# A change to a kernel

A Trainium2 kernel in raw Bass. Each change is traced through the code before it is run; then its result is given, and at the end why.

## The inputs

From the reference program:

~~~python
D_MODEL = 1024
BATCH = 1
SEQ = 1024
DEPTH = 1
HEAD_DIM = 64
NSA_HEADS = 8
NSA_KV_HEADS = 2
NSA_GROUP = NSA_HEADS // NSA_KV_HEADS
SB_HEADS = 8
MIX_WIDTH = (NSA_HEADS + SB_HEADS) * HEAD_DIM
ROPE_THETA = 500000.0
ROPE_DIM = HEAD_DIM // 4
CMP_LEN = 32
CMP_STRIDE = 16
CMP_HIDDEN = 256
SEL_LEN = 64
SEL_TOP = 16
SEL_BONUS = 1.0e4
WINDOW = 512
Q_BLOCK = 128
N_GROUPS = 4
EXPERTS_PER_GROUP = 4
N_EXPERTS = N_GROUPS * EXPERTS_PER_GROUP
TOP_K_IN_GROUP = 2
EXPERT_FF = 512
MOE_BLOCK = 128
EPS = 1e-6
NEG = -1e30
N_Q = NSA_HEADS * HEAD_DIM
N_KV = 3 * 2 * NSA_KV_HEADS * HEAD_DIM
N_GATE = NSA_HEADS * 3
N_SB = 3 * SB_HEADS * HEAD_DIM
IN_COLS = N_Q + N_KV + N_GATE + N_SB
kernel_name = "hymba_nsa_stickbreak_hiermoe"
_drawn_inputs = setup_inputs
def setup_inputs(seed: int = 0) -> dict:
    key = jax.random.key(seed)
    ks = jax.random.split(key, 24)
    L, D = DEPTH, D_MODEL
    nrm = lambda k, shape, fan: jax.random.normal(k, shape, jnp.float32) * (fan ** -0.5)
    gain = lambda k, shape: 1.0 + 0.02 * jax.random.normal(k, shape, jnp.float32)
    return {
        "x": jax.random.normal(ks[0], (BATCH, SEQ, D), jnp.float32),
        "positions": jnp.broadcast_to(jnp.arange(SEQ, dtype=jnp.int32), (BATCH, SEQ)),
        "attn_norm_w": gain(ks[1], (L, D)),
        "w_in": nrm(ks[2], (L, D, IN_COLS), D),
        "cmp_pe_k": 0.02 * jax.random.normal(ks[3], (L, CMP_LEN, HEAD_DIM), jnp.float32),
        "cmp_pe_v": 0.02 * jax.random.normal(ks[4], (L, CMP_LEN, HEAD_DIM), jnp.float32),
        "cmp_k_w1": nrm(ks[5], (L, CMP_LEN * HEAD_DIM, CMP_HIDDEN), CMP_LEN * HEAD_DIM),
        "cmp_k_w2": nrm(ks[6], (L, CMP_HIDDEN, HEAD_DIM), CMP_HIDDEN),
        "cmp_v_w1": nrm(ks[7], (L, CMP_LEN * HEAD_DIM, CMP_HIDDEN), CMP_LEN * HEAD_DIM),
        "cmp_v_w2": nrm(ks[8], (L, CMP_HIDDEN, HEAD_DIM), CMP_HIDDEN),
        "nsa_out_norm_w": gain(ks[9], (L, NSA_HEADS * HEAD_DIM)),
        "sb_out_norm_w": gain(ks[10], (L, SB_HEADS * HEAD_DIM)),
        "w_out": nrm(ks[11], (L, MIX_WIDTH, D), MIX_WIDTH),
        "ffn_norm_w": gain(ks[12], (L, D)),
        "router_group_w": nrm(ks[13], (L, D, N_GROUPS), D),
        "router_group_b": 0.01 * jax.random.normal(ks[14], (L, N_GROUPS), jnp.float32),
        "router_expert_w": nrm(ks[15], (L, D, N_EXPERTS), D),
        "router_expert_b": 0.01 * jax.random.normal(ks[16], (L, N_EXPERTS), jnp.float32),
        "w_gate": nrm(ks[17], (L, N_EXPERTS, D, EXPERT_FF), D),
        "w_up": nrm(ks[18], (L, N_EXPERTS, D, EXPERT_FF), D),
        "w_down": nrm(ks[19], (L, N_EXPERTS, EXPERT_FF, D), EXPERT_FF),
        "final_norm_w": gain(ks[20], (D,)),
    }
def setup_inputs(seed=0):
    import zlib
    import numpy as np
    out = dict(_drawn_inputs(seed))
    spreads = {}
    factors = {'cmp_pe_k': 8.0,
     'nsa_out_norm_w': 3.229,
     'sb_out_norm_w': 2.932,
     'ffn_norm_w': 2.705,
     'router_group_b': 5.171,
     'router_expert_b': 8.0,
     'final_norm_w': 2.928}
    for name, (base, spread) in spreads.items():
        noise = np.random.default_rng([zlib.crc32(name.encode()), seed]).standard_normal(out[name].shape)
        drawn = base * np.exp(spread * noise) if base else spread * noise
        out[name] = __import__('jax').numpy.asarray(drawn.astype(out[name].dtype))
    for name, factor in factors.items():
        out[name] = (out[name] * factor).astype(out[name].dtype)
    return out
~~~

## The kernel

This version passes the check below. Parts that the changes do not touch are left out, as marked.

~~~python
from contextlib import ExitStack
import numpy as np
import concourse.bass as bass
# ... lines 4 to 9 stand in the diff
ACT = mybir.ActivationFunctionType
AX_X = mybir.AxisListType.X
P = 128
T = 1024
D = 1024
NT = T // P
ND = D // P
BANK = 512
DH = 64
HALF = DH // 8
NSA_H, KV_G, SB_H = 8, 2, 8
R_G = NSA_H // KV_G
# ... lines 22 to 29 left out
CMP_LEN, CMP_STRIDE, CMP_HID = 32, 16, 256
N_CMP = 64
WIN_TILES = 512 // P
N_EXP, N_GRP, E_PG, FF = 16, 4, 4, 512
NF = FF // P
BLK = 128
MAX_BLK = 2 * T // BLK + N_EXP
ROWS = (MAX_BLK + 1) * BLK
# ... lines 38 to 68 left out
class Link:
    def __init__(self, eng, sem):
        self.eng, self.sem, self.n = eng, sem, 0
    def __call__(self, ins):
        self.n += 1
        ins.then_inc(self.sem, 1)
        self.eng.wait_ge(self.sem, self.n)
    def restart(self):
        self.eng.sem_clear(self.sem)
# ... lines 78 to 90 left out
def view(region, off, *shape):
    n = int(np.prod(shape))
    ap = region[:, off:off + n]
    if len(shape) == 2:
        ap = ap.rearrange("p (a b) -> p a b", b=shape[1])
    if len(shape) == 3:
        ap = ap.rearrange("p (a b c) -> p a b c", b=shape[1], c=shape[2])
    if len(shape) == 4:
        ap = ap.rearrange("p (a b c d) -> p a b c d", b=shape[1], c=shape[2], d=shape[3])
    return ap
KB = 256
def hidden_states(nc, ctx, m, a):
    sem = lambda n: ctx.enter_context(nc.semaphore(n))
    x_in = [sem(f"x_in{j}") for j in range(4)]
    const_in, small_in, x_sq, x_norm, h_tr, h_free, x_rstd, x_ln = map(
        sem, ("const_in", "small_in", "x_sq", "x_norm", "h_tr", "h_free", "x_rstd", "x_ln"))
# ... lines 107 to 112 left out
    ps = m.ps
    freq = cst[:, C_FREQ:C_FREQ + 8]
    with nc.Block() as block:
        @block.sync
        def _(sp):
            sp.dma_start(x[:, 0, :], a.x[0:P, :]).then_inc(x_in[0], 16)
            sp.dma_start(cst, a.cst).then_inc(const_in, 16)
            sp.dma_start(m.ident[:], a.cst[:, C_ID:C_ID + P]).then_inc(const_in, 16)
            with nc.allow_non_contiguous_dma("gain columns, 12 KiB in all"):
                for dst, src in ((m.w_attn, a.attn_norm_w), (m.w_ffn, a.ffn_norm_w)):
                    sp.dma_start(dst[:], src.rearrange("(c p) -> p c", p=P)).then_inc(small_in, 16)
# ... lines 124 to 126 left out
            for j in range(1, 4):
                sp.dma_start(x[:, j, :], a.x[j * P:(j + 1) * P, :]).then_inc(x_in[j], 16)
            for j in range(4):
                sp.wait_ge(h_tr, 2 * j + 2)
                sp.dma_start(x[:, j, :], a.x[(4 + j) * P:(5 + j) * P, :]).then_inc(x_in[j], 16)
            for g in range(2):
                sp.dma_start(m.w_ring[:, g, :, :], a.w_in_rows[:, :, m.groups[g]:m.groups[g] + BANK]).then_inc(m.w_loaded[g], 16)
            with nc.allow_non_contiguous_dma("the gate columns, 96 bytes a row"):
                sp.dma_start(m.w_gates[:], a.w_in_rows[:, :, COL_GATE:COL_GATE + N_GATE]).then_inc(m.w_gates_loaded, 16)
                sp.dma_start(m.w_router[:, :, 0:N_GRP], a.router_group_w.rearrange("(c p) n -> p c n", p=P)).then_inc(m.router_in, 16)
                sp.dma_start(m.w_router[:, :, N_GRP:N_GRP + N_EXP], a.router_expert_w.rearrange("(c p) n -> p c n", p=P)).then_inc(m.router_in, 16)
                sp.dma_start(m.b_router[:, 0:N_GRP], a.router_group_b.partition_broadcast(P)).then_inc(m.router_in, 16)
                sp.dma_start(m.b_router[:, N_GRP:N_GRP + N_EXP], a.router_expert_b.partition_broadcast(P)).then_inc(m.router_in, 16)
        @block.scalar
        def _(act):
# ... lines 142 to 144 left out
            with act.Fori(0, 2) as it:
                for j in range(4):
                    act.wait_ge(x_in[j], it * 16 + 16)
# ... lines 148 to 151 left out
                    table_rsqrt(act, m, x_ln, it * 4 + j + 1, m.rstd[:, j:j + 1], m.stat[:, j:j + 1], D).then_inc(x_rstd, 1)
        @block.vector
        def _(dve):
# ... lines 155 to 191 left out
            with dve.Fori(0, 2) as it:
                link.restart()
                for j in range(4):
# ... lines 195 to 197 left out
                    for half in range(2):
                        dve.wait_ge(h_tr, it * 8 + 2 * j + half + 1)
# ... lines 200 to 204 left out
        def _(pe):
            pe.sem_inc(h_free, 2)
            pe.wait_ge(const_in, 32)
            with pe.Fori(0, 2) as it:
                for j in range(4):
                    pe.wait_ge(x_norm, it * 4 + j + 2)
                    for half in range(2):
# ... lines 212 to 214 left out
                        ins.then_inc(h_tr, 1)
def projections(nc, ctx, m, a):
    sem = lambda n: ctx.enter_context(nc.semaphore(n))
# ... lines 218 to 223 left out
    ps = m.ps
    NB = 4
    stage = view(m.S, 0, 4, BANK)
    rows = view(m.S, 4 * BANK, 2, BANK)
# ... lines 228 to 234 left out
    with nc.Block() as block:
        @block.sync
        def _(sp):
            sp.wait_ge(mm, NT)
            sp.dma_start(m.w_ring[:, 0, :, :], a.w_in_rows[:, :, COL_SBV:COL_SBV + BANK]).then_inc(m.w_loaded[0], 16)
# ... lines 240 to 248 left out
            with sp.Fori(0, LOOPC // 2) as it:
                for j in range(2):
# ... lines 251 to 254 left out
                    with sp.If(it < LOOPC // 2 - 1):
                        sp.wait_ge(mm, N_ROW + it * 4 + 2 * j + 2)
                        sp.dma_start(chunk[:, j], a.w_in_rows[:, :, bass.ds(COL_SBQ + (it * 2 + j + 2) * P, P)]).then_inc(chunk_in[j], 16)
        @block.tensor
        def _(pe):
            def product(n, t, w):
                if n >= NB:
                    pe.wait_ge(mm_free, n - NB + 1)
                for c in range(ND):
                    ins = pe.matmul(ps[:, n % NB, :], m.hT[:, c, t * P:(t + 1) * P], w[:, c, :], start=c == 0, stop=c == ND - 1)
                ins.then_inc(mm, 1)
# ... lines 266 to 312 left out
        def _(act):
            for t in range(NT):
# ... lines 315 to 317 left out
                act.activation(rows[:, t % 2], ps[:, t % NB, :], ACT.Copy).then_inc(mm_free, 1)
            for t in range(NT):
# ... lines 320 to 322 left out
                act.activation(rows[:, n % 2], ps[:, n % NB, :], ACT.Copy).then_inc(rot_in, 1)
                act.activation(m.vsw[:, t, :, :], ps[:, n % NB, :].rearrange("p (w v c) -> p w v c", w=2, v=2)[:, :, 1, :],
                               ACT.Copy).then_inc(mm_free, 1)
            act.wait_ge(gate_mm, 1)
            act.activation(m.gates[:].rearrange("p a b -> p (a b)"), ps[:, 6, 0:NT * N_GATE], ACT.Exp, scale=-1.0).then_inc(gate_exp, 1)
            for t in range(NT):
# ... lines 329 to 332 left out
                act.activation(stage[:, t % 4], ps[:, n % NB, :], ACT.Copy).then_inc(mm_free, 1)
            with act.Fori(0, LOOPC // 2) as it:
                for n in range(4):
                    act.wait_ge(mm, it * 4 + N_ROW + n + 1)
                    act.wait_ge(stored[n], it * 16 + 32)
                    act.activation(stage[:, n], ps[:, n, :], ACT.Copy).then_inc(mm_free, 1)
            for g in range(KV_G):
                for half in range(2):
                    n = N_ROW + N_LOOP + 2 * g + half
                    act.wait_ge(mm, n + 1)
                    act.activation(m.ckv[:, g, half * BANK:(half + 1) * BANK], ps[:, n % NB, :], ACT.Copy).then_inc(mm_free, 1)
# ... lines 344 to 386 left out
class Count:
    def __init__(self, sem, steps, credit=0):
        self.sem, self.credit = sem, credit
        self.upto = [0]
        for s in steps:
            self.upto.append(self.upto[-1] + s)
        self.total = self.upto[-1]
# ... lines 394 to 400 left out
def stick_breaking(nc, ctx, m, a):
    sem = lambda n: ctx.enter_context(nc.semaphore(n))
# ... lines 403 to 428 left out
    ps = m.ps
# ... lines 430 to 435 left out
    def cols(span):
        h, b0, b1, at = span
# ... lines 438 to 440 left out
    with nc.Block() as block:
# ... lines 442 to 462 left out
        def _(pe):
            pe.sem_inc(trans.sem, trans.credit)
            pe.sem_inc(summed.sem, summed.credit)
            def score(it, n):
# ... lines 467 to 470 left out
                for span in spans:
                    h, b0, b1, at = span
# ... lines 473 to 478 left out
            def transpose(it, n):
                pe.wait_ge(prob.sem, prob.after(it, n))
                pe.wait_ge(moved.sem, moved.after(it, n - 2))
                for c in range(width[n] // P):
                    ins = pe.transpose(ps[:, 4 + n % 2, c * P:(c + 1) * P], C[:, n % 4, c * P:(c + 1) * P], m.ident[:])
                ins.then_inc(trans.sem, 1)
            def weigh(it, n):
# ... lines 486 to 490 left out
                for span in spans:
                    h, b0, b1, at = span
# ... lines 493 to 535 left out
        def _(dve):
# ... lines 537 to 541 left out
            def exponent(it, n):
# ... lines 543 to 547 left out
                for x, span in enumerate(spans):
                    h, b0, b1, at = span
# ... lines 550 to 568 left out
def compression(nc, ctx, m, a):
    sem = lambda n: ctx.enter_context(nc.semaphore(n))
    pe_t, pe_c, blocks, hid, hexp, hsilu, fin, clink = map(
        sem, ("cmp_pe_t", "cmp_pe_c", "cmp_blocks", "cmp_hid", "cmp_exp", "cmp_silu", "cmp_fin", "cmp_link"))
    ps = m.ps
# ... lines 574 to 578 left out
    with nc.Block() as block:
        @block.tensor
        def _(pe):
# ... lines 582 to 584 left out
            for kv in range(2):
                lo = kv * DH
# ... lines 587 to 600 left out
        def _(dve):
# ... lines 602 to 606 left out
            for g in range(KV_G):
                src = m.ckv[:, g].rearrange("p (n l) -> p l n", l=CMP_STRIDE)
# ... lines 609 to 612 left out
            for kv in range(2):
                for c in range(2):
# ... lines 615 to 621 left out
                    else:
                        dst = hv[:, c]
# ... lines 624 to 638 left out
def native_sparse(nc, ctx, m, a):
    sem = lambda n: ctx.enter_context(nc.semaphore(n))
# ... lines 641 to 648 left out
    blocks = [b1 - b0 for _, _, _, b0, b1 in items]
    one = [1] * N
    two = [int(b > 4) for b in blocks]
    first, users, owner, at = [], [], [-1] * 4, 0
    for n in range(N):
        nb = 1 + two[n]
        if at + nb > 4:
            at = 0
# ... lines 657 to 659 left out
        at = (at + nb) % 4
# ... lines 661 to 672 left out
    ps = m.ps
# ... lines 674 to 676 left out
    gate = view(m.S, 3 * T + 4 * N_CMP, NT, 3 * R_G)
# ... lines 678 to 686 left out
    with nc.Block() as block:
        @block.sync
        def _(sp):
            sp.dma_start(m.w_out, a.w_out.rearrange("(c p) n -> p c n", p=P)).then_inc(m.w_out_in, 16)
            sp.wait_ge(zeroed, 2)
            with sp.Fori(0, KV_G) as g:
                sp.wait_ge(summed.sem, g * N + summed.credit)
                sp.dma_start(q, m.qT[:, bass.ds(g * 2, 2), :]).then_inc(loaded, 16)
                for group, mine in ((0, g < 1), (1, g > 0)):
                    with sp.If(mine):
                        for up in range(2):
                            for kind in range(2):
                                sp.dma_start(keys[up * DH:(up + 1) * DH, kind, up], m.kT[group * DH:(group + 1) * DH, kind, :]).then_inc(loaded, 16)
                for b in range(2):
                    sp.dma_start(v[:, b], m.vsw[:, :, b, bass.ds(g * DH, DH)]).then_inc(loaded, 16)
# ... lines 702 to 706 left out
                sp.dma_start(gate, m.gates[:, :, bass.ds(g * 3 * R_G, 3 * R_G)]).then_inc(loaded, 16)
        LOADS = 16 * 12
        @block.tensor
        def _(pe):
            for c in (transA, transB, summed):
                pe.sem_inc(c.sem, c.credit)
            def score(it, n):
                kind, i, h, b0, b1 = items[n]
# ... lines 715 to 736 left out
            def transpose(it, n):
                pe.wait_ge(prob.sem, prob.after(it, n))
                for half, t in ((0, transA), (1, transB))[0:1 + two[n]]:
                    g = turns.index((n, half))
                    for use, mv in ((0, movedA), (1, movedB)):
                        if g < 2:
                            pe.wait_ge(mv.sem, mv.after(it, -1))
                        elif turns[g - 2][1] == use:
                            pe.wait_ge(mv.sem, mv.after(it, turns[g - 2][0]))
                    for c in range(4 * half, min(4 * half + 4, blocks[n])):
                        ins = pe.transpose(ps[:, bank_of(n, half), (c - 4 * half) * P:(c - 4 * half + 1) * P],
                                           Pr[:, n % 4, c * P:(c + 1) * P], m.ident[:])
                    ins.then_inc(t.sem, 1)
            def weigh(it, n):
                kind, i, h, b0, b1 = items[n]
# ... lines 752 to 772 left out
        def _(act):
            act.sem_inc(prob.sem, prob.credit)
            act.sem_inc(movedA.sem, movedA.credit)
            with act.Fori(0, KV_G) as it:
                for s in range(N + LAG_T):
                    if s < N:
                        kind = items[s][0]
# ... lines 780 to 789 left out
                    if s >= LAG_T:
# ... lines 791 to 794 left out
                        act.activation(PT[:, n % 2, 0:w], ps[:, bank_of(n, 0), 0:w], ACT.Copy).then_inc(movedA.sem, 1)
        @block.vector
        def _(dve):
            dve.memset(kc.rearrange("p a b -> p (a b)"), 0.0).then_inc(zeroed, 1)
            dve.memset(vc.rearrange("p a b -> p (a b)"), 0.0).then_inc(zeroed, 1)
            dve.sem_inc(added.sem, added.credit)
            dve.sem_inc(movedB.sem, movedB.credit)
            link = Link(dve, dlink)
            def shift_of(it, n):
                kind = items[n][0]
                dve.wait_ge(scores.sem, scores.after(it, n))
                dve.wait_ge(prob.sem, prob.after(it, n - 4))
                if kind == "cmp":
# ... lines 808 to 812 left out
                    dve.tensor_tensor(p, s, mx[:, n % 4, 0:R_G].unsqueeze(2).broadcast_to([P, R_G, N_CMP]),
                                      ALU.subtract).then_inc(shift.sem, 1)
# ... lines 815 to 824 left out
            def add(it, n):
                kind, i, h, _, _ = items[n]
# ... lines 827 to 857 left out
def mix_and_route(nc, ctx, m, a):
    sem = lambda n: ctx.enter_context(nc.semaphore(n))
    U = 4
    one = [1] * U
    x_in = [sem(f"res_in{j}") for j in range(2)]
    o_sq = Count(sem("mix_sq"), one)
    o_norm = Count(sem("mix_norm"), one, 3)
    o_tr = Count(sem("mix_tr"), [2] * U, 5)
    oT_in = Count(sem("mix_oT"), [2] * U, 2)
# ... lines 867 to 870 left out
    h_tr = Count(sem("ffn_tr"), [2] * U, 5)
    hT_in = Count(sem("ffn_hT"), [2] * U, 2)
# ... lines 873 to 877 left out
    ps = m.ps
    xt, oT, hr = view(m.V, 0, 2, D), view(m.V, 2 * D, 2, ND, P), view(m.V, 4 * D, 2, D)
    hT, junk = view(m.S, 0, 2, ND, P), view(m.S, 2 * D, D)
# ... lines 881 to 883 left out
    with nc.Block() as block:
        @block.sync
        def _(sp):
            sp.sem_inc(stored[0], 16)
            sp.sem_inc(stored[1], 16)
            sp.dma_start(m.list_d.rearrange("(p n) o -> p (n o)", p=P), m.zero_i[:]).then_inc(m.list_zero, 16)
            with sp.Fori(0, NT // U) as it:
                for n in range(U + 2):
                    if n < U:
                        sp.wait_ge(x1_done.sem, x1_done.after(it, n - 2))
                        sp.dma_start(xt[:, n % 2], a.x[bass.ds((it * U + n) * P, P), :]).then_inc(x_in[n % 2], 16)
                    if n >= 2:
                        k = n - 2
                        sp.wait_ge(h_norm.sem, h_norm.after(it, k))
                        sp.dma_start(m.h_d[bass.ds((it * U + k) * P, P), :], hr[:, k % 2]).then_inc(stored[k % 2], 16)
# ... lines 899 to 924 left out
        def _(dve):
            for c in (o_norm, oT_in, x1_done, h_norm, hT_in, logit_in):
                dve.sem_inc(c.sem, c.credit)
            link = Link(dve, dlink)
            def gain(it, n, tr, done, w, dst, bank, used):
                dve.wait_ge(used.sem, used.after(it, n - 2))
                for half in range(2):
                    dve.wait_ge(tr.sem, tr.after(it, n) - 1 + half)
                    dve.tensor_tensor(dst[:, n % 2, 4 * half:4 * half + 4, :], ps[:, bank + half, :].rearrange("p (c n) -> p c n", n=P),
                                      w[:, 4 * half:4 * half + 4].unsqueeze(2).broadcast_to([P, 4, P]), ALU.mult).then_inc(done.sem, 1)
            with dve.Fori(0, NT // U) as it:
                link.restart()
                for s in range(U + 2):
# ... lines 938 to 947 left out
                    if 1 <= s <= U:
# ... lines 949 to 951 left out
                        dve.wait_ge(x_in[n % 2], it * 16 * (U // 2) + 16 * (n // 2) + 16)
# ... lines 953 to 956 left out
                        dve.wait_ge(stored[n % 2], it * 16 * (U // 2) + 16 * (n // 2) + 16)
                        dve.wait_ge(h_tr.sem, h_tr.after(it, n - 2))
# ... lines 959 to 968 left out
        def _(pe):
            for c in (o_tr, proj, h_tr, logit):
                pe.sem_inc(c.sem, c.credit)
            pe.wait_ge(m.w_out_in, 16)
            pe.wait_ge(m.router_in, 64)
            with pe.Fori(0, NT // U) as it:
                for s in range(U + 2):
# ... lines 976 to 992 left out
                    if s >= 2:
                        n = s - 2
                        pe.wait_ge(h_norm.sem, h_norm.after(it, n))
                        for half in range(2):
# ... lines 997 to 1000 left out
                            ins.then_inc(h_tr.sem, 1)
# ... lines 1002 to 1006 left out
def route(nc, ctx, m, a):
    sem = lambda n: ctx.enter_context(nc.semaphore(n))
    link_s, dif, ex_s, hot, rank, table, listed = map(
        sem, ("route_link", "route_dif", "route_exp", "route_hot", "route_rank", "route_table", "route_listed"))
    ps = m.ps
# ... lines 1012 to 1016 left out
    sel, H1, H2, dst, pick = (r16(k) for k in range(5))
    cnt, nb, end, start = (m.S[:, 1280 + 16 * k:1296 + 16 * k] for k in range(4))
# ... lines 1019 to 1025 left out
    with nc.Block() as block:
        @block.vector
        def _(dve):
# ... lines 1029 to 1036 left out
            dve.tensor_tensor(df, gl, over4(gmax), ALU.subtract).then_inc(dif, 1)
# ... lines 1038 to 1043 left out
            dve.tensor_tensor(ex, m2, m1, ALU.subtract).then_inc(dif, 1)
# ... lines 1045 to 1064 left out
            d16 = dst.rearrange("p t g e -> p t (g e)")
            link(dve.tensor_tensor(d16, ps[:, 0, 0:NT * N_EXP].rearrange("p (t e) -> p t e", e=N_EXP),
                                   start.unsqueeze(1).broadcast_to([P, NT, N_EXP]), ALU.add))
            for k, hot_ in enumerate((H1, H2)):
                link(dve.tensor_tensor(pick, hot_, dst, ALU.mult))
# ... lines 1070 to 1072 left out
            dve.tensor_copy(m.blocks[:, 0:N_EXP], nb)
            dve.tensor_copy(m.blocks[:, N_EXP:2 * N_EXP], end).then_inc(table, 1)
# ... lines 1075 to 1081 left out
        def _(pe):
            pe.wait_ge(hot, 1)
            for t in range(NT):
                for u in range(t + 1):
                    pe.matmul(ps[:, 0, t * N_EXP:(t + 1) * N_EXP], m.tri[:] if u == t else m.ones_b[:], m.hot[:, u, :],
                              start=u == 0, stop=u == t)
            for t in range(NT):
                ins = pe.matmul(ps[:, 1, 0:N_EXP], m.ones_b[:], m.hot[:, t, :], start=t == 0, stop=t == NT - 1)
            ins.then_inc(rank, 1)
        @block.gpsimd
        def _(pool):
            pool.wait_ge(m.list_zero, 16)
            pool.wait_ge(table, 1)
            for k in range(2):
                for t in range(NT):
                    pool.indirect_dma_start(m.list_d, bass.IndirectOffsetOnAxis(ap=m.dest[:, k, t:t + 1], axis=0),
# ... lines 1098 to 1136 stand in the diff
            for j in range(2):
                pool.wait_ge(m.h_stored[j], 80)
            n = blocks_in_all(pool)
            with pool.Fori(0, n + 1) as b:
                pool.sem_clear(idx_s)
                pool.wait_ge(x_tr, b + 1)
                pool.tensor_copy(m.row_now[:], m.row_tok[:, bass.ds(b, 1)]).then_inc(idx_s, 1)
                pool.wait_ge(idx_s, 1)
                pool.indirect_dma_start(xg, None, m.h_d, bass.IndirectOffsetOnAxis(ap=m.row_now[:], axis=0)).then_inc(gathered, 16)
                pool.wait_ge(gathered, b * 16 + 16)
        @block.tensor
# ... lines 1148 to 1230 stand in the diff
    gathered = [sem("end_g0"), sem("end_g1")]
    idx_s = sem("end_idx")
    added = Count(sem("end_added"), one, 3)
    sq = Count(sem("end_sq"), one)
    done = Count(sem("end_done"), one, 3)
    stored = [sem("out_stored0"), sem("out_stored1")]
    aln, dlink, wf = sem("end_ln"), sem("end_dlink"), sem("end_wf")
    y = view(m.X, 0, 2, 2, D)
    acc, junk, w = view(m.X, 4 * D, 2, D), view(m.X, 6 * D, D), view(m.X, 7 * D, D)
    o = view(m.Y, 0, 2, D)
    st = view(m.S, 0, 2, 8)
    with nc.Block() as block:
        @block.gpsimd
        def _(pool):
            n = pool.value_load(m.blocks[0:1, 2 * N_EXP - 1:2 * N_EXP], min_val=N_EXP, max_val=MAX_BLK)
            unused = pool.value_load(m.blocks[0:1, 3 * N_EXP:3 * N_EXP + 1], min_val=1, max_val=MAX_BLK + 1 - N_EXP)
# ... lines 1247 to 1253 stand in the diff
                        pool.tensor_copy(m.dest_now[:, s, k:k + 1], m.dest[:, k, bass.ds(it * 2 + s, 1)]).then_inc(idx_s, 1)
                        pool.wait_ge(idx_s, 2 * s + k + 1)
                        pool.indirect_dma_start(y[:, s, k], None, m.y_d, bass.IndirectOffsetOnAxis(ap=m.dest_now[:, s, k:k + 1], axis=0)).then_inc(gathered[s], 16)
        @block.vector
        def _(dve):
            dve.sem_inc(added.sem, added.credit)
            dve.sem_inc(done.sem, done.credit)
            link = Link(dve, dlink)
            dve.wait_ge(wf, 16)
            with dve.Fori(0, NT // 2) as it:
                link.restart()
                for s in range(2):
                    t = it * 2 + s
                    dve.wait_ge(gathered[s], it * 32 + 32)
                    x1 = m.x1[:, bass.ds(t, 1), :].rearrange("p a b -> p (a b)")
                    wt = [m.weight[:, k, bass.ds(t, 1)] for k in range(2)]
# ... lines 1270 to 1273 left out
                    newton_rsqrt(dve, link, st[:, s, 4:5], st[:, s, 0:1], D)
# ... lines 1275 to 1278 left out
        def _(act):
            act.preload_act_table_set("natural_log_exp_and_others")
            link = Link(act, aln)
            with act.Fori(0, NT // 2) as it:
# ... lines 1283 to 1291 left out
        def _(sp):
            for s in range(2):
                sp.sem_inc(stored[s], 16)
            sp.dma_start(w, a.final_norm_w.partition_broadcast(P)).then_inc(wf, 16)
            with sp.Fori(0, NT // 2) as it:
                for s in range(2):
                    sp.wait_ge(done.sem, done.after(it, s))
                    sp.dma_start(out[bass.ds((it * 2 + s) * P, P), :], o[:, s]).then_inc(stored[s], 16)
# ... lines 1300 to 1304 left out
def build(nc, a, out):
    m = Mem()
    with ExitStack() as ctx:
        sb = lambda n, s, d=F32: ctx.enter_context(nc.sbuf_tensor(n, s, d))
        sem = lambda n: ctx.enter_context(nc.semaphore(n))
        m.ident = sb("ident", [P, P])
# ... lines 1311 to 1318 left out
        m.idx_c = sb("idx_c", [P, C_ALL - C_KEY])
        m.w_attn = sb("w_attn", [P, ND])
        m.w_mix = sb("w_mix", [P, ND])
        m.w_ffn = sb("w_ffn", [P, ND])
        m.pos = sb("pos", [P, NT], I32)
        m.trig = sb("trig", [P, 2, NT, 8])
        m.eps, m.clip, m.one = sb("eps", [P, 1]), sb("clip", [P, 1]), sb("one", [P, 1])
        m.stat = sb("stat", [P, 8])
        m.rstd = sb("rstd", [P, 8])
        m.w_gates = sb("w_gates", [P, ND, N_GATE])
# ... lines 1329 to 1340 stand in the diff
        m.w_ring = view(m.Y, 0, 2, ND, BANK)
        m.groups = [0, COL_SEL, COL_SBV]
        m.w_loaded = [sem("w_loaded0"), sem("w_loaded1")]
        m.w_gates_loaded = sem("w_gates_loaded")
        m.router_in = sem("router_in")
        m.qT = view(m.Z, 0, 4, T)
        m.kT = view(m.Z, 16 * KB, 2, T)
        m.vsw = view(m.Z, 24 * KB, NT, 2, P)
        m.ckv = view(m.Z, 32 * KB, KV_G, T)
        m.mark = sb("mark", [P, 1])
        m.sbqk_rows = nc.dram_tensor("sb_qk_scratch", (2 * SB_H * DH, T), F32, kind="Internal").ap()
        m.sbv_d = nc.dram_tensor("sb_v_scratch", (NT, P, BANK), F32, kind="Internal").ap()
        m.w_out = view(m.Y, 0, ND, D)
        m.w_out_in = sem("w_out_in")
        m.x1 = view(m.Z, 0, NT, D)
        m.logits = sb("logits", [P, NT, N_GRP + N_EXP])
        m.hot = sb("hot", [P, NT, N_EXP], BF16)
        m.weight = sb("weight", [P, 2, NT])
        m.dest = sb("dest", [P, 2, NT], I32)
        m.dest_now = sb("dest_now", [P, 2, 2], I32)
        m.tokens = sb("tokens", [P, NT], I32)
        m.blocks = sb("blocks", [P, 3 * N_EXP + 1], I32)
        m.row_tok = sb("row_tok", [P, MAX_BLK + 1], I32)
# ... lines 1364 to 1372 stand in the diff
        m.o = view(m.X, 0, NT, D)
        m.w2 = sb("cmp_w2", [P, 2, 2, 2, DH])
        m.pe_rows = sb("cmp_pe", [CMP_LEN, 2, DH])
        m.kc = sb("kc", [P, KV_G, N_CMP])
        m.vc = sb("vc", [P, KV_G, DH])
        m.cmp_w = sem("cmp_w_loaded")
        hidden_states(nc, ctx, m, a)
        projections(nc, ctx, m, a)
        stick_breaking(nc, ctx, m, a)
        compression(nc, ctx, m, a)
# ... lines 1383 to 1387 left out
class Args:
    pass
def kernel(**inputs):
# ... lines 1391 to 1394 left out
    for name in INPUTS:
# ... lines 1396 to 1399 left out
        a.__dict__[name] = nc.dram_tensor(name, arr.shape, mybir.dt.from_np(arr.dtype), kind="ExternalInput").ap()
    arrays["shape_constants"] = constants()
    a.cst = nc.dram_tensor("shape_constants", (P, C_ALL), F32, kind="ExternalInput").ap()
    a.w_gate_rows = a.w_gate.rearrange("e d f -> (e d) f")
    a.w_up_rows = a.w_up.rearrange("e d f -> (e d) f")
    a.w_down_rows = a.w_down.rearrange("e f d -> (e f) d")
# ... lines 1406 to 1410 left out
~~~

## The check

Each version is built for the chip and then run in the instruction-level simulator with its race detector on. The run must end, and the outputs must be finite and agree with the reference within bounds. A version can fail by a data race, a semaphore race, a deadlock, NaN or inf, wrong values, a read of memory that it has not written, or a refusal by the build. The simulator fills memory that was never written with NaN and refuses most reads of bytes that still belong to an earlier tile.

## Change 1, to the kernel above

~~~diff
--- before.py
+++ after.py
@@ -4,6 +4,7 @@
 from concourse import mybir
 from concourse.alu_op_type import AluOpType as ALU
 F32 = mybir.dt.float32
+F32R = mybir.dt.float32r
 BF16 = mybir.dt.bfloat16
 I32 = mybir.dt.int32
 U32 = mybir.dt.uint32
@@ -1098,39 +1099,74 @@
                                             m.tokens[:, t:t + 1], None).then_inc(listed, 16)
         @block.sync
         def _(sp):
-            load_expert(sp, nc, m, a, 0, 0)
-            load_expert(sp, nc, m, a, 1, 1)
+            for i in range(4):
+                load_matrix(sp, m, a, i, i % 3, i // 3)
             sp.wait_ge(listed, 16 * 2 * NT)
             with nc.allow_non_contiguous_dma("17 KiB of row numbers, to one block a column"):
                 sp.dma_start(m.row_tok[:], m.list_d.rearrange("(b p) o -> p (b o)", p=P)).then_inc(m.rows_in, 16)
-def load_expert(eng, nc, m, a, slot, e):
-    g, u, d = m.expert[slot]
-    eng.dma_start(g, a.w_gate_rows[bass.ds(e * D, D), :].rearrange("(c p) f -> p c f", p=P)).then_inc(m.wg_in[slot], 16)
-    eng.dma_start(u, a.w_up_rows[bass.ds(e * D, D), :].rearrange("(c p) f -> p c f", p=P)).then_inc(m.wu_in[slot], 16)
-    eng.dma_start(d, a.w_down_rows[bass.ds(e * FF, FF), :].rearrange("(c p) f -> p c f", p=P)).then_inc(m.wd_in[slot], 16)
+class Weights:
+    def __init__(self, m):
+        self.raw = [view(region, 0, 8, BANK) for region in (m.X, m.Y, m.M, m.V)]
+        X, Y, M, V, Z = (m.as_r32[name] for name in "XYMVZ")
+        self.low = [view(region, 0, 8, BANK) for region in (X, Y, M, V)]
+        high = [view(region, 8 * BANK, 8, BANK) for region in (X, Y, M)]
+        self.high = [(h[:, 0:4], h[:, 4:8]) for h in high] + [(view(V, 8 * BANK, 4, BANK), view(Z, NT * D, 4, BANK))]
+    def hi(self, slot, u, n=1):
+        return self.high[slot][u // 4][:, u % 4:u % 4 + n]
+    def lo(self, slot, u, n=1):
+        return self.low[slot][:, u:u + n]
+def load_matrix(eng, m, a, i, kind, e):
+    rows, src = (FF, a.w_down_rows) if kind == 2 else (D, (a.w_gate_rows, a.w_up_rows)[kind])
+    dst = m.weights.raw[i % 4].rearrange("p a b -> p (a b)").rearrange("p (c f) -> p c f", c=rows // P)
+    eng.dma_start(dst, src[bass.ds(e * rows, rows), :].rearrange("(c p) f -> p c f", p=P)).then_inc(m.w_raw[i % 4], 16)
 def experts(nc, ctx, m, a):
     sem = lambda n: ctx.enter_context(nc.semaphore(n))
-    idx_s, x_tr, x_in, g_mm, u_mm, silu, hidden, h_tr, h_in, y_mm, y_out = map(
-        sem, ("moe_idx", "moe_x_tr", "moe_x_in", "moe_gate", "moe_up", "moe_silu", "moe_hidden", "moe_h_tr", "moe_h_in",
-              "moe_down", "moe_y_out"))
+    w_hi, w_lo = sem("moe_w_hi"), sem("moe_w_lo")
+    idx_s, x_tr, x_full, x_hi, x_in = map(sem, ("moe_idx", "moe_x_tr", "moe_x_full", "moe_x_hi", "moe_x_in"))
+    g_mm, u_mm, silu, hidden = map(sem, ("moe_gate", "moe_up", "moe_silu", "moe_hidden"))
+    h_tr, h_hi, h_in, y_mm, y_out = map(sem, ("moe_h_tr", "moe_h_hi", "moe_h_in", "moe_down", "moe_y_out"))
     gathered, m.y_stored, m.y_zeroed, zeroed = sem("moe_gathered"), sem("moe_y_stored"), sem("moe_y_zeroed"), sem("moe_zeros")
-    zeros = m.M[:, NF * D:NF * D + D]
-    ps = m.ps
-    xg, xT = view(m.S, 0, D), view(m.S, D, ND, P)
-    sg, hm, hT, y = view(m.S, 2 * D, FF), view(m.S, 2 * D + FF, FF), view(m.S, 3 * D, NF, P), view(m.S, 3 * D + FF, D)
+    ps, w = m.ps, m.weights
+    R = 4
+    PASSES = N_EXP // R
+    SLOTS = 4
+    S = m.as_r32["S"]
+    xg, xf, hm = view(m.S, 0, D), view(m.S, 2 * D, ND, P), view(m.S, 3 * D, FF)
+    xh, xl = view(S, D, ND, P), view(S, 2 * D, ND, P)
+    hh, hl = view(S, 3 * D + FF, NF, P), view(S, 4 * D, NF, P)
+    y, zeros = view(m.S, 4 * D + FF, D), view(m.S, 5 * D + FF, D // 2)
+    H = FF // 2
+    U, HT = (1, 7), (4, 1)
     def blocks_in_all(eng):
         return eng.value_load(m.blocks[0:1, 2 * N_EXP - 1:2 * N_EXP], min_val=N_EXP, max_val=MAX_BLK)
+    def blocks_of(eng, it, r):
+        return [eng.value_load(m.blocks[0:1, bass.ds(c * N_EXP + it * R + r, 1)], min_val=2 - c, max_val=MAX_BLK - 2 + c) for c in (2, 1)]
+    def arrived(it, i):
+        return it * (16 * 3 * R // SLOTS) + 16 * (i // SLOTS + 1)
+    def split(it, i, q):
+        return it * (4 * 3 * R) + 4 * i + q + 1
     with nc.Block() as block:
         @block.sync
         def _(sp):
             sp.wait_ge(zeroed, 1)
             with sp.Fori(blocks_in_all(sp), MAX_BLK + 1) as b:
-                sp.dma_start(m.y_d[bass.ds(b * P, P), :], zeros).then_inc(m.y_zeroed, 16)
-            with sp.Fori(0, (N_EXP - 2) // 2) as it:
-                for slot in range(2):
-                    end = sp.value_load(m.blocks[0:1, bass.ds(N_EXP + it * 2 + slot, 1)], min_val=1, max_val=MAX_BLK)
+                for half in range(2):
+                    sp.dma_start(m.y_d[bass.ds(b * P, P), half * BANK:(half + 1) * BANK], zeros).then_inc(m.y_zeroed, 16)
+            def loads(it, r, gate):
+                end = sp.value_load(m.blocks[0:1, bass.ds(N_EXP + it * R + r, 1)], min_val=1, max_val=MAX_BLK)
+                e = it * R + r + 1
+                sp.wait_ge(g_mm, end)
+                load_matrix(sp, m, a, 3 * (r + 1) + 1, 1, e)
+                sp.wait_ge(u_mm, end * 2 + 2)
+                load_matrix(sp, m, a, 3 * (r + 1) + 2, 2, e)
+                if gate:
                     sp.wait_ge(y_mm, end + 1)
-                    load_expert(sp, nc, m, a, slot, it * 2 + slot + 2)
+                    load_matrix(sp, m, a, 3 * (r + 1) + 3, 0, e + 1)
+            with sp.Fori(0, PASSES - 1) as it:
+                for r in range(R):
+                    loads(it, r, True)
+            for r in range(R - 1):
+                loads(PASSES - 1, r, r < R - 2)
         @block.gpsimd
         def _(pool):
             pool.wait_ge(m.rows_in, 16)
@@ -1148,83 +1184,153 @@
         def _(pe):
             pe.sem_inc(x_tr, 1)
             pe.sem_inc(y_mm, 1)
-            pe.sem_inc(u_mm, 1)
+            pe.sem_inc(u_mm, 2)
+            pe.sem_inc(h_tr, 2)
             def transpose_x(b):
                 pe.wait_ge(gathered, b * 16 + 16)
-                for half in range(2):
-                    for c in range(4):
-                        k = 4 * half + c
-                        ins = pe.transpose(ps[:, 2 + half, c * P:(c + 1) * P], xg[:, k * P:(k + 1) * P], m.ident[:])
+                for c in range(ND):
+                    ins = pe.transpose(ps[:, 2 + c // 4, c % 4 * P:(c % 4 + 1) * P], xg[:, c * P:(c + 1) * P], m.ident[:])
                 ins.then_inc(x_tr, 1)
+            def transpose_h(b, half):
+                pe.wait_ge(hidden, b * 2 + half + 1)
+                for f in range(2):
+                    ins = pe.transpose(ps[:, HT[half], f * P:(f + 1) * P], hm[:, (2 * half + f) * P:(2 * half + f + 1) * P], m.ident[:])
+                ins.then_inc(h_tr, 1)
+            def product(out, left, slot, u, cols, start, stop):
+                high, low = left
+                hi, lo = (f(slot, u).rearrange("p a b -> p (a b)")[:, cols] for f in (w.hi, w.lo))
+                pe.matmul(out, high, hi, start=start, stop=False)
+                pe.matmul(out, high, lo, start=False, stop=False)
+                return pe.matmul(out, low, hi, start=False, stop=stop)
             transpose_x(0)
-            with pe.Fori(0, N_EXP // 2) as it:
-                for slot in range(2):
-                    wg, wu, wd = m.expert[slot]
-                    n = pe.value_load(m.blocks[0:1, bass.ds(it * 2 + slot, 1)], min_val=1, max_val=NT)
-                    before = pe.value_load(m.blocks[0:1, bass.ds(2 * N_EXP + it * 2 + slot, 1)], min_val=0, max_val=MAX_BLK)
-                    with pe.Fori(0, n) as k:
-                        b = before + k
-                        pe.wait_ge(m.wg_in[slot], it * 16 + 16)
-                        pe.wait_ge(m.wu_in[slot], it * 16 + 16)
-                        pe.wait_ge(m.wd_in[slot], it * 16 + 16)
+            with pe.Fori(0, PASSES) as it:
+                for r in range(R):
+                    g, u, d = 3 * r, 3 * r + 1, 3 * r + 2
+                    first, end = blocks_of(pe, it, r)
+                    with pe.Fori(first, end) as b:
                         pe.wait_ge(x_in, b + 1)
                         pe.wait_ge(silu, b + 1)
                         for c in range(ND):
-                            ins = pe.matmul(ps[:, 0, :], xT[:, c, :], wg[:, c, :], start=c == 0, stop=c == ND - 1)
+                            if c % 2 == 0:
+                                pe.wait_ge(w_lo, split(it, g, c // 2))
+                            ins = product(ps[:, 0, :], (xh[:, c], xl[:, c]), g % SLOTS, c, slice(0, FF), c == 0, c == ND - 1)
                         ins.then_inc(g_mm, 1)
-                        pe.wait_ge(hidden, b + 1)
-                        for c in range(ND):
-                            ins = pe.matmul(ps[:, 1, :], xT[:, c, :], wu[:, c, :], start=c == 0, stop=c == ND - 1)
-                        ins.then_inc(u_mm, 1)
+                        for half in range(2):
+                            cols = slice(half * H, (half + 1) * H)
+                            for c in range(ND):
+                                if half == 0 and c % 2 == 0:
+                                    pe.wait_ge(w_lo, split(it, u, c // 2))
+                                ins = product(ps[:, U[half], 0:H], (xh[:, c], xl[:, c]), u % SLOTS, c, cols, c == 0, c == ND - 1)
+                            ins.then_inc(u_mm, 1)
+                        transpose_h(b, 0)
                         transpose_x(b + 1)
-                        pe.wait_ge(hidden, b + 2)
-                        pe.wait_ge(h_in, b + 1)
+                        transpose_h(b, 1)
+                        pe.wait_ge(y_out, b + 1)
                         for f in range(NF):
-                            ins = pe.transpose(ps[:, 4, f * P:(f + 1) * P], hm[:, f * P:(f + 1) * P], m.ident[:])
-                        ins.then_inc(h_tr, 1)
-                        pe.wait_ge(h_in, b + 2)
-                        pe.wait_ge(y_out, b + 1)
-                        for half in range(2):
-                            for f in range(NF):
-                                ins = pe.matmul(ps[:, 5 + half, :], hT[:, f, :], wd[:, f, half * BANK:(half + 1) * BANK],
-                                                start=f == 0, stop=f == NF - 1)
+                            if f % 2 == 0:
+                                pe.wait_ge(h_in, b * 2 + f // 2 + 1)
+                            pe.wait_ge(w_lo, split(it, d, f))
+                            for half in range(2):
+                                ins = product(ps[:, 5 + half, :], (hh[:, f], hl[:, f]), d % SLOTS, 2 * f + half, slice(0, BANK),
+                                              f == 0, f == NF - 1)
                         ins.then_inc(y_mm, 1)
         @block.scalar
         def _(act):
             act.preload_act_table_set("silu_and_others")
             act.sem_inc(silu, 1)
-            act.sem_inc(h_in, 1)
             act.sem_inc(y_out, 1)
             act.sem_inc(m.y_stored, 16)
-            n = blocks_in_all(act)
-            with act.Fori(0, n) as b:
+            def high_halves(it, i):
+                act.wait_ge(m.w_raw[i % SLOTS], arrived(it, i))
+                for q in range(4):
+                    act.activation(w.hi(i % SLOTS, 2 * q, 2), w.raw[i % SLOTS][:, 2 * q:2 * q + 2], ACT.Copy).then_inc(w_hi, 1)
+            def rows_high(b):
+                act.wait_ge(x_full, b + 1)
+                act.activation(xh, xf, ACT.Copy).then_inc(x_hi, 1)
+            def hidden_of(b):
                 act.wait_ge(g_mm, b + 1)
-                act.wait_ge(hidden, b + 1)
-                act.activation(sg, ps[:, 0, :], ACT.Silu).then_inc(silu, 1)
-                act.wait_ge(h_tr, b + 1)
+                act.wait_ge(h_tr, b * 2 + 2)
+                act.activation(hm, ps[:, 0, :], ACT.Silu).then_inc(silu, 1)
                 act.wait_ge(y_mm, b + 1)
-                act.activation(hT.rearrange("p a b -> p (a b)"), ps[:, 4, :], ACT.Copy).then_inc(h_in, 1)
+                for half in range(2):
+                    act.wait_ge(h_tr, b * 2 + half + 3)
+                    act.activation(hh[:, 2 * half:2 * half + 2],
+                                   ps[:, HT[half], 0:2 * P].rearrange("p (a b) -> p a b", b=P), ACT.Copy).then_inc(h_hi, 1)
+                rows_high(b + 1)
+            def rows_out(b):
                 act.wait_ge(y_mm, b + 2)
                 act.wait_ge(m.y_stored, b * 16 + 16)
                 act.activation(y, ps[:, 5:7, :].rearrange("p a b -> p (a b)"), ACT.Copy).then_inc(y_out, 1)
                 act.wait_ge(y_out, b + 2)
                 act.dma_start(m.y_d[bass.ds(b * P, P), :], y).then_inc(m.y_stored, 16)
+            def last_before(it, r):
+                return act.value_load(m.blocks[0:1, bass.ds(N_EXP - 1 + it * R + r, 1)], min_val=1, max_val=MAX_BLK) - 1
+            rows_high(0)
+            high_halves(0, 0)
+            with act.Fori(0, PASSES) as it:
+                for r in range(R):
+                    high_halves(it, 3 * r + 1)
+                    high_halves(it, 3 * r + 2)
+                    first, end = blocks_of(act, it, r)
+                    if r:
+                        rows_out(last_before(it, r))
+                    else:
+                        with act.If(it > 0):
+                            rows_out(last_before(it, r))
+                    hidden_of(first)
+                    if r < R - 1:
+                        high_halves(it, 3 * r + 3)
+                    else:
+                        with act.If(it < PASSES - 1):
+                            high_halves(it, 3 * r + 3)
+                    with act.If(first + 1 < end):
+                        with act.Fori(first + 1, end) as b:
+                            rows_out(b - 1)
+                            hidden_of(b)
+            rows_out(blocks_in_all(act) - 1)
         @block.vector
         def _(dve):
             dve.memset(zeros, 0.0).then_inc(zeroed, 1)
-            dve.sem_inc(hidden, 1)
-            n = blocks_in_all(dve)
+            def low_halves(it, i):
+                raw = w.raw[i % SLOTS]
+                for q in range(4):
+                    dve.wait_ge(w_hi, split(it, i, q))
+                    dve.tensor_tensor(w.lo(i % SLOTS, 2 * q, 2), raw[:, 2 * q:2 * q + 2], w.hi(i % SLOTS, 2 * q, 2), ALU.subtract).then_inc(w_lo, 1)
             def rows_in(b):
                 dve.wait_ge(x_tr, b + 2)
-                dve.wait_ge(u_mm, b + 1)
-                dve.tensor_tensor(xT, ps[:, 2:4, :].rearrange("p a (c n) -> p (a c) n", n=P),
-                                  m.w_ffn[:].unsqueeze(2).broadcast_to([P, ND, P]), ALU.mult).then_inc(x_in, 1)
+                dve.wait_ge(u_mm, b * 2 + 2)
+                dve.tensor_tensor(xf, ps[:, 2:4, :].rearrange("p a (c n) -> p (a c) n", n=P),
+                                  m.w_ffn[:].unsqueeze(2).broadcast_to([P, ND, P]), ALU.mult).then_inc(x_full, 1)
+                dve.wait_ge(x_hi, b + 1)
+                dve.tensor_tensor(xl, xf, xh, ALU.subtract).then_inc(x_in, 1)
+            def hidden_of(b):
+                dve.wait_ge(silu, b + 2)
+                for half in range(2):
+                    c = slice(half * H, (half + 1) * H)
+                    dve.wait_ge(u_mm, b * 2 + half + 3)
+                    dve.tensor_tensor(hm[:, c], hm[:, c], ps[:, U[half], 0:H], ALU.mult).then_inc(hidden, 1)
+                for half in range(2):
+                    fs = slice(2 * half, 2 * half + 2)
+                    dve.wait_ge(h_hi, b * 2 + half + 1)
+                    dve.tensor_tensor(hl[:, fs], ps[:, HT[half], 0:2 * P].rearrange("p (a b) -> p a b", b=P),
+                                      hh[:, fs], ALU.subtract).then_inc(h_in, 1)
+                rows_in(b + 1)
             rows_in(0)
-            with dve.Fori(0, n) as b:
-                dve.wait_ge(silu, b + 2)
-                dve.wait_ge(u_mm, b + 2)
-                dve.tensor_tensor(hm, sg, ps[:, 1, :], ALU.mult).then_inc(hidden, 1)
-                rows_in(b + 1)
+            low_halves(0, 0)
+            with dve.Fori(0, PASSES) as it:
+                for r in range(R):
+                    low_halves(it, 3 * r + 1)
+                    low_halves(it, 3 * r + 2)
+                    first, end = blocks_of(dve, it, r)
+                    hidden_of(first)
+                    if r < R - 1:
+                        low_halves(it, 3 * r + 3)
+                    else:
+                        with dve.If(it < PASSES - 1):
+                            low_halves(it, 3 * r + 3)
+                    with dve.If(first + 1 < end):
+                        with dve.Fori(first + 1, end) as b:
+                            hidden_of(b)
 def combine(nc, ctx, m, a, out):
     sem = lambda n: ctx.enter_context(nc.semaphore(n))
     one = [1, 1]
@@ -1247,7 +1353,7 @@
             with pool.Fori(0, NT // 2) as it:
                 pool.sem_clear(idx_s)
                 pool.wait_ge(m.y_stored, n * 16 + 16)
-                pool.wait_ge(m.y_zeroed, unused * 16)
+                pool.wait_ge(m.y_zeroed, unused * 32)
                 for s in range(2):
                     pool.wait_ge(added.sem, added.after(it, s - 2))
                     for k in range(2):
@@ -1329,12 +1435,11 @@
         m.gates = sb("gates", [P, NT, N_GATE])
         m.w_router = sb("w_router", [P, ND, N_GRP + N_EXP])
         m.b_router = sb("b_router", [P, N_GRP + N_EXP])
-        m.X = sb("X", [P, 32 * KB])
-        m.Y = sb("Y", [P, 32 * KB])
-        m.Z = sb("Z", [P, 40 * KB])
-        m.V = sb("V", [P, 24 * KB])
-        m.S = sb("S", [P, 24 * KB])
-        m.M = sb("M", [P, 32 * KB])
+        m.as_r32 = {}
+        for name, kib in (("X", 32), ("Y", 32), ("Z", 40), ("V", 24), ("S", 24), ("M", 32)):
+            at = -(-nc.sbuf_base // 32) * 32
+            m.__dict__[name] = sb(name, [P, kib * KB])
+            m.as_r32[name] = nc.alloc_sbuf_tensor_at(name + "_r32", [P, kib * KB], F32R, offset=at)
         m.ps = ctx.enter_context(nc.psum_tensor("ps", [P, 8, BANK], F32))
         m.hT = view(m.X, 0, ND, T)
         m.keys = view(m.M, 0, 2, 2, T)
@@ -1364,9 +1469,8 @@
         m.row_now = sb("row_now", [P, 1], I32)
         m.zero_i = sb("zero_i", [P, MAX_BLK + 1], I32)
         m.list_zero, m.rows_in = sem("list_zero"), sem("rows_in")
-        m.expert = [(view(m.X, 0, ND, FF), view(m.X, ND * FF, ND, FF), view(m.M, 0, NF, D)),
-                    (view(m.Y, 0, ND, FF), view(m.Y, ND * FF, ND, FF), view(m.V, 0, NF, D))]
-        m.wg_in, m.wu_in, m.wd_in = ([sem(f"w{k}_in{j}") for j in range(2)] for k in "gud")
+        m.weights = Weights(m)
+        m.w_raw = [sem(f"w_raw{j}") for j in range(4)]
         m.list_d = nc.dram_tensor("row_list_scratch", (ROWS, 1), I32, kind="Internal").ap()
         m.h_d = nc.dram_tensor("h_scratch", (T, D), F32, kind="Internal").ap()
         m.y_d = nc.dram_tensor("y_scratch", (ROWS, D), F32, kind="Internal").ap()
~~~

### Trace

1. Hunks in order.
- F32R, the float32r dtype name, is added.
- `route`, sync: four `load_matrix` calls replace two `load_expert` calls. They touch the first 4096 elements of X, Y, M, V and `w_raw[0..3]`.
- `Weights`: raw and low share bytes (F32 and F32R names). High lies in X, Y, M at 4096:8192, V at 4096:6144, and Z at 8192:10240.
- `experts` head: new semaphores, and S laid out again (xg, xh, xf/xl, hm, hh, hl, y, zeros).
- sync: zeroing in two DMAs a block; `loads` waits on g_mm, u_mm, y_mm.
- PE: three products per chunk; u in banks 1 and 7, hidden transposes in banks 4 and 1; credits u_mm 2, h_tr 2.
- ACT: high halves, `hidden_of`, `rows_out`. DVE: low halves, subtractions.
- `combine`: `unused * 32`.
- `build`: aliases through `alloc_sbuf_tensor_at`; `w_raw`.

2. Sizes. S holds 24*256 = 6144 elements. The ranges are xg 0:1024, xh 1024:2048, xf and xl 2048:3072, hm 3072:3584, hh 3584:4096, hl 4096:4608, y 4608:5632 and zeros 5632:6144. They fit exactly. Z holds 10240 and its high part is 8192 + 2048 = 10240. V: 4096 + 2048 = 6144. `m.x1` takes Z 0:8192, so it stays intact. The aliases add no allocation by their form: `at` is the base rounded up to 32, taken just before `sb`. Whether `sb` lands there is the builder's affair, and the printed lines give no sign against it.

3. Matrix numbering. A pass has 12 matrices and 12 % 4 = 0, so slots repeat per pass. `arrived(it, i)` is 48*it + 16*(i//4+1), and each slot gets 3 loads of 16 in a pass: 48. For r=3, i=12: 48*it+64 = 48*(it+1)+16, the first load of slot 0 in the next pass. `split` is 48*it+4i+q+1, and the order 0, then 3r+1, 3r+2, 3r+3 is increasing on both ACT and DVE.
Loads: the route block brings gate0, up0, down0, gate1. `loads(0,0)` brings up1 (4), down1 (5), gate2 (6). `loads(2,3)` has e=12 and brings up12, down12, gate13. The tail brings up13, down13, gate14; up14, down14, gate15; up15, down15. All 48 matrices come once.

4. Is a slot overwritten under its readers? Matrix 3r+4 replaces gate 3r after `sp.wait_ge(g_mm, end)`. g_mm has no credit, so `end` means every gate product of that expert. Matrix 3r+5 replaces up 3r+1 after u_mm >= 2*end+2, with credit 2. Matrix 3r+6 replaces down after y_mm >= end+1, with credit 1. ACT's writes of hi follow `arrived`, hence follow PE. DVE's lo writes wait for w_hi. PE's last w_lo wait of the old matrix proves that ACT and DVE had finished reading raw. Closed.

5. Chunk addressing. Gate and up: unit c is row chunk c, and q=c//2 covers it. Down: the view has c=4 rows of 1024, so unit 2f+half belongs to q=f, and `split(it, d, f)` is the right wait. `hi(slot, 2q, 2)` never straddles the two parts, since 2q%4 is 0 or 2. For `u`, half 1 repeats units already waited for.

6. First use of the high areas. V 4096:6144 is `hr` of `mix_and_route`, whose stores to h_d may still be in flight; the pool waits `m.h_stored[j]` only inside `experts`. Could ACT's `high_halves(0, 3)` overwrite hr early? Matrix 3 comes after `hidden_of(first)`, which waits g_mm 1, which needs x_in 1, the transpose of block 0 and `gathered`, which follows the pool's wait for 80. Even `rows_high(0)` waits x_full behind that gather. Closed. The raw areas loaded in the route block lie inside those the old loads wrote: X and Y are halved, and M 0:4096 and V 0:4096 are the same.

7. x pipeline. `rows_in(b)` waits x_tr b+2 (credit 1, transposes 0..b) and u_mm 2b+2 (credit 2, blocks 0..b-1 done), so xf may overwrite xl. ACT writes xh after x_full b+1. DVE waits x_hi b+1 before `tensor_tensor(xl, xf, xh)`, which is exactly in place, element on element, in 4-byte types. PE waits x_in b+1. Banks 2 and 3: `transpose_x(b+1)` follows x_in b+1, so DVE has read them.

8. Hidden pipeline, b=0 then b=5. Silu into hm waits h_tr 2b+2: 2 at b=0 is the credit, 12 at b=5 is ten earlier transposes. DVE waits silu b+2 and u_mm 2b+half+3 (3, 4; then 13, 14), matching 2+2b+half+1. `transpose_h` waits hidden 2b+half+1, with no credit now and the old credit line removed. hm columns 256:512 written by DVE do not meet PE's read of 0:256. ACT waits h_tr 2b+half+3, DVE waits h_hi 2b+half+1, PE waits h_in 2b+f//2+1. Counts agree. hh is overwritten only after y_mm b+1, and hl behind h_hi.

9. PSUM. The Trainium skill's PSUM page gives an error for two engines on one bank and quadrant at once, reads included.
- Bank 0: the gate write waits silu b+1.
- Bank 1: u half 0, read by DVE, then `transpose_h(b,1)` after hidden 2b+2, so both DVE reads are over. ACT reads it, and DVE only after h_hi 2b+2. The next u write follows PE's wait for h_in 2b+2.
- Bank 4: ACT, then DVE after h_hi 2b+1; the next write follows h_in.
- Bank 7: written while DVE reads bank 1, and reused after hidden 2b+2.
- Banks 5, 6: PE waits y_out b+1, ACT waits y_mm b+2. The two open groups sit in different banks.
Only the first product of each group has start, so no flag clears a live sum.

10. Deadlock. ACT at r=1 does high(4), high(5), then `rows_out(last of expert 0)`. Does anything needed for load 5 hang on that later `rows_out`? Load 5 needs the u products of expert 0's last block, which need x_in, silu and w_lo of matrix 1, all earlier. Down of that block needs y_out for the block before, issued before `hidden_of(last)`. high(6) needs y_mm of expert 0 and comes after `hidden_of(first)` of expert 1. That needs gate 3, already split at r=0. For an expert with one block the `If(first + 1 < end)` skips. At it=0, r=0 `rows_out` is skipped, and at it>0 index 15+4*it is the previous expert's end. Matrix 12 in the last pass is skipped on both engines. After the last block, `rows_in(n)` and `rows_high(n)` use the gather of block n that `Fori(0, n + 1)` provides. The chain runs through.

11. Value bounds. `blocks_of` gives first in 0..32 and end in 1..31. The 2048 assignments over 16 experts, each with at least one block, give at most 31 blocks, since padding totals under 16*128. `last_before` is at most 31, and 31*128+128 = 4096 <= ROWS = 4224.

12. Zeroing. Each unused block gets two DMAs of 512 columns, 32 counts, and `combine` waits unused*32, the full total, so no partial count is taken for completion. Source and y_d rows are disjoint from the live ones. `combine`'s st at S 0:16 meets neither y nor zeros.

13. Operands and precision. Each matmul has both operands F32R, and xh, xl, hh, hl, hi and lo are all written under F32R names by ACT or DVE before PE reads them. The transposes keep F32 on both sides. Outputs are fp32 of at most 512 columns, one bank. high*hi + high*lo + low*hi drops only low*low. The Trainium skill does not say how float32r rounds; if it rounds on write, the subtraction recovers the rest, and the error is small.

14. Weighing. No fault was found. The riskiest new access is the high half in V over `hr`, closed by the pool's `m.h_stored` wait ahead of the gather that ACT's path depends on. Next is bank 1's double use, closed by `hidden` and `h_in`. What remains is the address agreement of the alias tensors and the builder's view of float32r. The forecast is a pass.

Verdict before the run: it passes the check (chance of passing: 86 in 100).

### Result

The version passed the check.

## Why change 1 passed

A near version was refused by the build:

~~~text
AssertionError: SBUF tensor X_r32_49 offset=22800 not aligned to 32
  line 1512, in kernel: build(nc, a, out)
  line 1442, in build: m.as_r32[name] = nc.alloc_sbuf_tensor_at(name + "_r32", [P, kib * KB], F32R, offset=at)
~~~

From that version to this one:

~~~diff
--- before.py
+++ after.py
@@ -1438,5 +1438,5 @@
         m.as_r32 = {}
         for name, kib in (("X", 32), ("Y", 32), ("Z", 40), ("V", 24), ("S", 24), ("M", 32)):
-            at = nc.sbuf_base
+            at = -(-nc.sbuf_base // 32) * 32
             m.__dict__[name] = sb(name, [P, kib * KB])
             m.as_r32[name] = nc.alloc_sbuf_tensor_at(name + "_r32", [P, kib * KB], F32R, offset=at)
~~~

The change makes the same SBUF bytes reachable under two names. `sb(name, [P, kib * KB])` is the F32 tensor that DMA fills, and `nc.alloc_sbuf_tensor_at(..., F32R, offset=at)` is the float32r name for the high and low halves. The builder places the first, while the kernel computes the address of the second. Reading `low` against `raw` in place, and `xl` over `xf`, is right only if both start at one address.

The line that keeps this right is `at = -(-nc.sbuf_base // 32) * 32`. In the near version `at` was `nc.sbuf_base`, and the build stopped with "X_r32_49 offset=22800 not aligned to 32". 22800 is 712 * 32 + 16, so the line now gives 22816. The later regions are each a multiple of 1024 bytes, so once X starts on 32 the rounding likely changes nothing for them. The deciding rule, that a tensor placed by hand must start on 32 bytes, comes from the message.

That `sb` rounds up the same way is likely: the wait chains are written for coinciding bytes, and the version passed. A rounding that disagreed with `sb` was not run.

The waits hold as well: slots are reloaded only after `g_mm`, `u_mm` or `y_mm`, and bank 1 changes use behind `hidden` and `h_in`.

On a chip. No chip run of this version is shown, and a pass in the simulator leaves that open.

The trace in hindsight. The forecast was right. Steps 4, 7, 8 and 9 decided it by closing the slot reloads, the in-place subtraction and the shared bank 1. Recounted: 4 + 12 * 3 + 3 + 3 + 2 = 48 matrices, 6144 elements in S, at most 31 live blocks, `ROWS` 4224.

Step 2 described the rounding to 32 but left the agreement with `sb` to the builder, so it rested on unseen behaviour. Step 14 put V over `hr` first and the alias address only among what remained, although the address is where the near version broke. Step 13 guessed at float32r rounding. The result settles that the builder accepts the aliases and the float32r operands, and that the values stay within bounds in the simulator.

To carry over. When a change places a second tensor by hand over an allocated one, work out the offset in bytes, check it against the builder's 32-byte alignment, and check that the allocator rounds its own base to the same address.
